# A change to a kernel

A Trainium2 kernel in raw Bass. Each change is traced through the code before it is run; then its result is given, and at the end why.

## The inputs

From the reference program:

~~~python
D_MODEL = 2048
BATCH = 1
SEQ = 256
DEPTH = 1
HEAD_DIM = 64
N_Q_HEADS = 16
N_KV_HEADS = 4
ATTN_WIDTH = N_Q_HEADS * HEAD_DIM
KV_WIDTH = N_KV_HEADS * HEAD_DIM
WINDOW = 128
BLOCK = 128
RWKV_HEAD = 64
N_RWKV_HEADS = 16
RWKV_WIDTH = N_RWKV_HEADS * RWKV_HEAD
DECAY_LORA = 64
AAA_LORA = 64
MV_LORA = 32
GATE_LORA = 160
RWKV_GN_EPS = 64e-5
ATTN_COLS = ATTN_WIDTH + 2 * KV_WIDTH
SHIFT_WIDTH = 3 * RWKV_WIDTH + DECAY_LORA + AAA_LORA + GATE_LORA
IN_WIDTH = ATTN_COLS + SHIFT_WIDTH + 2 * D_MODEL
N_GROUPS = 4
EXPERTS_PER_GROUP = 8
N_EXPERTS = N_GROUPS * EXPERTS_PER_GROUP
TOP_K = 2
EXPERT_HIDDEN = D_MODEL // 4
MOE_BLOCK = 128
NORM_EPS = 1e-5
kernel_name = "hybrid_swa_rwkv7_hmoe"
~~~

The reference program's inputs, by name, type and shape:

~~~text
x: float32 [1, 256, 2048]
attn_norm_w: float32 [1, 2048]
w_in: float32 [1, 2048, 8992]
shift_mix: float32 [1, 3360]
attn_sinks: float32 [1, 16]
rwkv_w0: float32 [1, 1024]
rwkv_w_up: float32 [1, 64, 1024]
rwkv_a0: float32 [1, 1024]
rwkv_a_up: float32 [1, 64, 1024]
rwkv_g_up: float32 [1, 160, 1024]
rwkv_k_k: float32 [1, 1024]
rwkv_k_a: float32 [1, 1024]
rwkv_r_k: float32 [1, 16, 64]
rwkv_ln_w: float32 [1, 1024]
rwkv_ln_b: float32 [1, 1024]
vres_down: float32 [0, 2048, 32]
vres_mix: float32 [0, 32]
vres_up: float32 [0, 32, 1024]
vres_v0: float32 [0, 1024]
w_branch_a: float32 [1, 1024, 2048]
w_branch_b: float32 [1, 1024, 2048]
w_out: float32 [1, 2048, 2048]
ffn_norm_w: float32 [1, 2048]
router_group_w: float32 [1, 2048, 4]
router_group_b: float32 [1, 4]
router_expert_w: float32 [1, 2048, 32]
router_expert_b: float32 [1, 32]
expert_w_gate: float32 [1, 32, 2048, 512]
expert_w_up: float32 [1, 32, 2048, 512]
expert_w_down: float32 [1, 32, 512, 2048]
final_norm_w: float32 [2048]
~~~

## The kernel

This version passes the check below. Parts that the changes do not touch are left out, as marked.

~~~python
import concourse.bass as bass
from concourse import mybir
from contextlib import ExitStack
F32 = mybir.dt.float32
F32R = mybir.dt.float32r
I32 = mybir.dt.int32
ALU = mybir.AluOpType
ACT = mybir.ActivationFunctionType
AX = mybir.AxisListType
P = 128
TOK = 256
TT = TOK // P
D = 2048
KT = D // P
# ... lines 15 to 18 left out
HALVES = 2
# ... lines 20 to 30 left out
LORA_W = 2 * LORA + GLORA
GA0 = LORA0 + LORA_W
# ... lines 33 to 37 left out
SLOT = 4096
RING = 4
# ... lines 40 to 43 left out
_at = 0
for _name, _n in VEC_ROWS:
# ... lines 46 to 51 left out
_at = 0
for _name, _n in CONST_COLS:
# ... lines 54 to 56 left out
def constants():
# ... lines 58 to 73 left out
    lv = [(t < x) & (t // (2 * b) == x // (2 * b)) & (t // b != x // b) for b in (1, 2, 4, 8, 16, 32)]
# ... lines 75 to 101 left out
def hybrid_layer(nc, a, out):
    with ExitStack() as ctx:
# ... lines 104 to 106 left out
        def S(name):
            if name not in sems:
                sems[name] = ctx.enter_context(nc.semaphore(name))
            return sems[name]
        ring = sb("ring", [P, RING, SLOT])
# ... lines 112 to 130 left out
        ps = ctx.enter_context(nc.psum_tensor("ps", [P, 8, 512], F32))
        def over(stack, name, shape, dt=F32R):
            return stack.enter_context(nc.sbuf_tensor(name, shape, dt))
        with ExitStack() as early:
            over(early, "below_w", [P, 15104], F32)
            w3 = [over(early, f"w_{x}", [P, 3, 1024]) for x in ("hi", "lo")]
            w1 = [over(early, f"w4_{x}", [P, 1, 1024]) for x in ("hi", "lo")]
# ... lines 138 to 143 stand in the diff
            n_hi, n_lo = (over(late, f"n_{x}", [P, KT, TOK]) for x in ("hi", "lo"))
            over(late, "below_v", [P, 25344 - 20480], F32)
            v3 = [over(late, f"v_{x}", [P, 3, 1024]) for x in ("hi", "lo")]
        arena = sb("arena", [P, 17152 + 15360])
        def C(name, n=None, at=0):
            w = dict(CONST_COLS)[name]
# ... lines 150 to 154 left out
        def A(at, n):
            return arena[:, at:at + n]
# ... lines 157 to 160 left out
        HT, ZB, LZ0, LW0, AT0, T0 = 0, 4096, 10240, 11008, 15104, 17152
        hT = A(HT, 4096).rearrange("p (k t) -> p k t", k=KT)
        zT = A(ZB, 6144).rearrange("p (c t) -> p c t", c=24)
        lz = A(LZ0, 768).rearrange("p (c t) -> p c t", c=3)
        wua, g1w, g2w, w0row = (A(LW0 + 1024 * i, 1024) for i in range(4))
# ... lines 166 to 173 stand in the diff
        probsT = U(2, 2).rearrange("p (b h q) -> p b h q", b=2, h=8)
        qT = U(4, 2).rearrange("p (c t) -> p c t", c=8)
        kTa = A(T0 + 6144, 512).rearrange("p (c t) -> p c t", c=2)
        vA = A(T0 + 6656, 512).rearrange("p (a c) -> p a c", a=TT)
        gates = [[A(8192 + 1024 * (2 * b + g), 1024).rearrange("p (a n) -> p a n", a=TT) for g in range(2)] for b in range(2)]
# ... lines 179 to 185 stand in the diff
        YS = A(27392, 512)
        GC, UC = A(27904, 512), A(28416, 512)
        OH = A(28928, 256)
        OHW = A(29184, 256)
        CTB = A(29440, 256)
        SGT = A(29696, 128)
        HIDT = A(29824, 128)
# ... lines 193 to 200 left out
        def cols(c0, half, w):
            return w_in[:, c0:c0 + w].rearrange("(k p) n -> p k n", p=P)[:, 8 * half:8 * half + 8, :]
        def slot(n, w=512):
            return ring[:, n % RING, 0:8 * w].rearrange("p (k n) -> p k n", k=8)
        def pieces(b):
            return [(w1[x][:, 0, :] if b == 3 else w3[x][:, b, :]) for x in range(2)]
        def hf(x, k, t0=0, n=TOK):
            return (h_hi, h_lo)[x][:, k, t0:t0 + n]
# ... lines 209 to 212 left out
        PRODUCTS = ((0, 0), (0, 1), (1, 0))
        UZ, UQ, UL, UM, UO = 48, 24, 6, 32, 32
        GD = 3
        UG = 8 * GD
        UX = UQ + UL + UG
# ... lines 218 to 239 left out
        def v_piece(x):
            c = x // 4
            s = c % RING if x < UM else c % 2
            return s, ring[:, s, 1024 * (x % 4):1024 * (x % 4) + 1024]
        def q_buffer(x):
            return x % 3, 4 + UZ + x - 2 if x >= 3 else 4 + UZ - 4 + x + 1
        NZ = 0
# ... lines 247 to 258 stand in the diff
                return A(12288 if p else 0, EW)
            return ring[:, 2:4, :].rearrange("p s n -> p (s n)") if p == 1 else ring[:, 0:2, :].rearrange("p s n -> p (s n)")
        def second_up(i):
            return FW if i == 0 else place(4)[:, 2048 * (i - 1):2048 * i]
        assert NM % RING == 0 and NO % RING == 0
# ... lines 264 to 274 left out
        def _(sp):
            def load(n, dst, src, turn=0, per=0):
                if per or n >= RING:
                    sp.wait_ge(S("chunk_used"), turn * per + (n - RING + 1))
                sp.dma_start(dst, src).then_inc(S(f"slot_full{n % RING}"), 16)
            xv = a["x"][0].rearrange("(a p) d -> p a d", p=P)
            sp.dma_start(cst[:, 0:256], a["consts"][:, 0:256]).then_inc(S("ident_in"), 16)
            for t in range(TT):
                sp.dma_start(x_raw[:, t, :], xv[:, t, :]).then_inc(S(f"x_in{t}"), 16)
            zc = w_in.rearrange("(k p) n -> p k n", p=P)
            for c in range(4):
                load(NZ + c, slot(NZ + c), cols(Z0 + 512 * (c // 2), c % 2, 512))
            with sp.Fori(1, 3) as i:
                for c in range(4):
                    b, h = divmod(c, 2)
                    load(NZ + c, slot(NZ + c), zc[:, 8 * h:8 * h + 8, bass.ds(i * RW + (Z0 + 512 * b), 512)], turn=i, per=4)
            for c in range(6):
# ... lines 292 to 303 stand in the diff
                        sp.dma_start(rw[:, :, o:o + n], a[key][0].rearrange("(k p) n -> p k n", p=P)).then_inc(S("rw_in"), 16)
            wo = a["w_out"][0].rearrange("(k p) n -> p k n", p=P)
            eg = a["expert_w_gate"][0].rearrange("e (p k) h -> p e (k h)", p=P)
# ... lines 307 to 313 stand in the diff
                if 2 <= c < 6:
# ... lines 315 to 321 stand in the diff
            def uload(i, expert, last_group=False):
                w = (eg, eu, ed)[i % 3][:, bass.ds(expert, 1), :].rearrange("p e n -> p (e n)")
                if last_group and i >= UPG - 3:
                    for ev, o, n in zip((("place1", "slot_full2"), ("slot_full0", "slot_full1", "up_last"),
                                         ("place3", "down_third", "down_last"))[i - UPG + 3],
                                        (0, SLOT, SLOT + 2048), (SLOT, 2048 if i >= UPG - 2 else SLOT, 2048)):
                        sp.dma_start(place(i)[:, o:o + n], w[:, o:o + n]).then_inc(S(ev), 16)
# ... lines 329 to 335 stand in the diff
            sp.wait_ge(S("lg_ps"), 1)
            sp.dma_start(second_up(0), eu[:, 1, 0:2048]).then_inc(S("place0"), 16)
            for r in range(1, 4):
                sp.wait_ge(S("g0_rows"), r)
                sp.dma_start(second_up(r), eu[:, 1, 2048 * r:2048 * r + 2048]).then_inc(S("place0"), 16)
            for i in range(5, UPG):
                sp.wait_ge(S("unit_used"), i - 3)
                uload(i, i // 3)
            with sp.Fori(1, GROUPS - 1) as g:
                experts = [sp.snap(g * GE + j) for j in range(GE)]
                for i in range(UPG):
                    sp.wait_ge(S("unit_used"), g * UPG + (i - 3))
                    uload(i, experts[i // 3])
            for i in range(UPG):
                sp.wait_ge(S("unit_used"), (GROUPS - 1) * UPG + (i - 3))
                uload(i, NEXP - GE + i // 3, True)
            def store_out(turn):
                for n in range(2 * TT):
                    t, h = divmod(n, 2)
                    sp.wait_ge(S("fin"), 2 * TT * turn + n + 1)
# ... lines 356 to 358 left out
            over = sp.value_load(flag[0:1, 0:1], min_val=0, max_val=1)
            store_out(0)
            sp.wait_ge(S("stored"), 32 * TT)
            with sp.If(over > 0):
                sp.wait_ge(S("unit_used"), UPG * GROUPS)
                with sp.Fori(0, NEXP) as e:
                    sp.wait_ge(S("fb_dn_ps"), e * 2 + 1)
                    for s in range(4):
                        w = (eg if s < 2 else eu)[:, bass.ds(e, 1), SLOT * (s % 2):SLOT * (s % 2) + SLOT]
                        sp.dma_start(ring[:, s, :], w.rearrange("p e n -> p (e n)")).then_inc(S("fb_up_in"), 16)
                    sp.wait_ge(S("fb_up_used"), e + 1)
# ... lines 370 to 374 left out
                sp.wait_ge(S("stored"), 64 * TT)
        @block.gpsimd
        def _(pool):
# ... lines 378 to 380 left out
            for dst, src in ((sink[:, :], a["attn_sinks"][0].partition_broadcast(P)), (wua[0:64, :], a["rwkv_w_up"][0]),
                             (wua[64:128, :], a["rwkv_a_up"][0]), (g1w[:, :], a["rwkv_g_up"][0, 0:128, :]),
                             (g2w[0:32, :], a["rwkv_g_up"][0, 128:160, :]), (w0row[0:1, :], a["rwkv_w0"]),
                             (rbias[:, 0:4], a["router_group_b"][0].partition_broadcast(P)),
# ... lines 385 to 391 stand in the diff
                        pool.wait_ge(S("v1_ps"), 10 * hh + 2 * (lv - 1))
# ... lines 393 to 398 stand in the diff
            for nb in range(4):
                if nb == 2:
                    pool.dma_start(x_sb[:, :, :], a["x"][0].rearrange("(a p) d -> p a d", p=P)).then_inc(S("x2_in"), 16)
# ... lines 402 to 409 left out
        def _(pe):
            mm = nc.tensor.matmul
            def full(n, turn=0, per=0):
                pe.wait_ge(S(f"slot_full{n % RING}"), turn * (16 * per // RING) + 16 * (n // RING + 1))
# ... lines 414 to 442 left out
            def unit(buf, out, ks, start, stop):
                hi, lo = pieces(buf)
# ... lines 445 to 460 left out
            for x in range(UQ):
# ... lines 462 to 479 left out
                last.then_inc(S("w_used"), 1)
            pe.wait_ge(S("qk_done"), 8)
            for y in range(UL):
                h, t = divmod(y, 3)
                m = (128, 128, 32)[t]
                pe.wait_ge(S("w_lo"), UZ + UQ + y + 1)
                hi, lo = pieces(q_buffer(UQ + y)[0])
# ... lines 487 to 490 left out
                last.then_inc(S("w_used"), 1)
            for y in range(UG):
# ... lines 493 to 495 left out
                pe.wait_ge(S("w_lo"), UZ + UQ + UL + y + 1)
                hi, lo = pieces(q_buffer(UQ + UL + y)[0])
                for t in range(TT):
                    for i in range(2):
                        for p, (w, v) in enumerate(PRODUCTS):
# ... lines 501 to 523 stand in the diff
            pe.wait_ge(S("qk_done"), 10)
            pe.wait_ge(S("va_done"), 2)
            pe.wait_ge(S("gate_out"), 4)
            for u in range(4):
                n, hg = divmod(u, 2)
                if u:
                    pe.wait_ge(S("pv_done"), u)
                for j in range(4):
                    for hp in range(2):
                        r = slice(64 * hp, 64 * hp + 64)
# ... lines 534 to 540 stand in the diff
                for kb in range(n + 1):
# ... lines 542 to 548 stand in the diff
                    kv = 2 * hg + hp
                    o = ps[64 * (j % 2):64 * (j % 2) + 64, 0, 128 * (2 * hp + j // 2):128 * (2 * hp + j // 2) + 128]
# ... lines 551 to 557 stand in the diff
            pairs = [(cp, hp, ci, j) for ci in range(2) for j in range(4) for hp in range(2) for cp in range(2)]
# ... lines 559 to 564 left out
            for hh in range(HALVES):
# ... lines 566 to 575 left out
                for j in range(HJ):
                    t = j // 2
                    if j % 2 == 0:
                        wl = mm(ps[:, t, :], lz[0:64, 0, 128 * t:128 * t + 128], wua[0:64, hc:hc + 512], start=True, stop=False)
                    else:
                        wl = mm(ps[:, t, :], C("ones")[0:1, :], w0row[0:1, hc:hc + 512], start=False, stop=True)
                    al = mm(ps[:, 2 + j // 2, 256 * (j % 2):256 * (j % 2) + 256],
# ... lines 583 to 589 stand in the diff
                        for cp in range(2):
# ... lines 591 to 597 left out
                pe.wait_ge(S("a_done"), hh + 1)
# ... lines 599 to 617 stand in the diff
                for cp, hp, ci, j in pairs:
# ... lines 619 to 624 left out
                for cp, hp, ci, j in pairs:
                    r, q, c = slice(64 * hp, 64 * hp + 64), slice(64 * cp, 64 * cp + 64), 2 * ci + cp
# ... lines 627 to 633 stand in the diff
                    r, q, c = slice(64 * hp, 64 * hp + 64), slice(64 * cp, 64 * cp + 64), 2 * ci + cp
# ... lines 635 to 637 left out
                for cp, hp, ci, j in pairs:
                    r = slice(64 * hp, 64 * hp + 64)
# ... lines 640 to 646 stand in the diff
                        last = tp(ps[:, ci, 128 * j:128 * j + 128], BT[:, j, 128 * ci:128 * ci + 128])
# ... lines 648 to 659 left out
                for lv in range(1, 6):
                    pe.wait_ge(S("ltm_done"), 5 * hh + lv)
                    pe.wait_ge(S("x_done"), 10 * hh + 2 * lv)
                    for cp, hp, ci, j in pairs:
                        q = slice(64 * cp, 64 * cp + 64)
                        last = mm(ps[across(cp, hp), hp, 256 * ci + 64 * j:256 * ci + 64 * j + 64], blk(U(6), hp, ci, j)[q],
# ... lines 666 to 672 stand in the diff
                    pe.wait_ge(S("v1_done"), 10 * hh + 2 * lv)
                    pe.wait_ge(S("xt_done"), 12 * hh + 2 * lv)
                    if lv < 5:
# ... lines 676 to 681 left out
                    for hp in range(2):
                        for cp, ci, j in quads:
                            w = across(cp, hp)
# ... lines 685 to 700 stand in the diff
                def nA(hp, ci, j):
# ... lines 702 to 706 left out
                for cp, hp, ci, j in pairs:
# ... lines 708 to 720 stand in the diff
                    y = ps[across(cp, hp), hp, o]
# ... lines 722 to 729 left out
                for c in (1, 2):
                    ci, cp = divmod(c, 2)
                    if c > 1:
                        pe.wait_ge(S("s_done"), 2 * hh + c - 1)
                    for j in range(HJ):
                        for hp in range(2):
                            r = slice(64 * hp, 64 * hp + 64)
                            o = 512 * cp + 256 * ci + 64 * j
# ... lines 738 to 744 stand in the diff
                    for j in range(HJ):
                        for hp in range(2):
                            r = slice(64 * hp, 64 * hp + 64)
# ... lines 748 to 754 stand in the diff
                    mm(o, g1w[:, hc + 128 * j:hc + 128 * j + 128], lz[:, 1, :], start=True, stop=False)
# ... lines 756 to 758 left out
                for j in range(HJ):
                    for ci in range(2):
# ... lines 761 to 769 stand in the diff
                        for p, (w, x) in enumerate(PRODUCTS):
# ... lines 771 to 857 left out
            def experts(g, first, last_group):
# ... lines 859 to 876 left out
                for j in range(GE):
# ... lines 878 to 888 left out
                    if new:
                        gate_rows(0, 3).then_inc(S("g0_rows"), 1)
                        pe.wait_ge(S("g0_rows"), 4)
                        pe.sem_inc(S("unit_used"), 1)
                    else:
                        landed(3 * j)
                        pe.wait_ge(S("gc_done"), g * 4 + j)
# ... lines 896 to 902 stand in the diff
                        first_scatter()
                    def up_wave(i):
                        if last_expert and i != 1:
                            ev, count = (("slot_full0", SLOT_LOADS), None, ("slot_full1", SLOT_LOADS), ("up_last", 0))[i]
                            pe.wait_ge(S(ev), count + 16)
# ... lines 908 to 971 left out
            over = pe.value_load(flag[0:1, 0:1], min_val=0, max_val=1)
# ... lines 973 to 1005 left out
        def _(act):
# ... lines 1007 to 1076 left out
            def lora_out(t):
                m = (128, 128, 32)[t]
                act.wait_ge(S("z_done"), 4 + 24)
                act.wait_ge(S("w_used"), 4 + UZ + UQ + 3 + t + 1)
                f(zs[0:m, t, :], ps[0:m, 4 + t, TOK:2 * TOK], ACT.Copy).then_inc(S("z_rest"), 1)
                act.wait_ge(S("zs_done"), 5 + 24 + t + 1)
                f(lz[0:m, t, :], zs[0:m, t, :], ACT.Copy, scale=omm[0:m, t:t + 1]).then_inc(S("za_done"), 1)
            gate_tile = [0]
            def gate_out():
                q = gate_tile[0]
                gate_tile[0] += 1
                b, t = divmod(q, 2)
# ... lines 1089 to 1095 stand in the diff
                    .then_inc(S("gate_out"), 1)
                act.wait_ge(S("gate_out"), q + 1)
                act.dma_start(gate_d[:, t, 512 * b:512 * b + 512], gtmp[:, t, :]).then_inc(S(f"gate_stored{t}"), 16)
            for x in range(UX + LAG):
                if x < UX:
                    n, src, shape = q_piece(x)
                    if x % 4 == 0 and x < UQ or x in (UQ, UQ + 3) or x >= UQ + UL and (x - UQ - UL) % 4 == 0:
                        act.wait_ge(S(f"slot_full{n % RING}"), 16 * (n // RING + 1))
                    buf, used = q_buffer(x)
                    act.wait_ge(S("w_used"), used)
                    f(shape(pieces(buf)[0]), src, ACT.Copy).then_inc(S("w_hi"), 1)
# ... lines 1107 to 1111 left out
                elif e == UQ - 1:
                    act.wait_ge(S("w_used"), 4 + UZ + UQ)
                    for t in range(TT):
                        f(vA[:, t, :], ps[:, 2 + t, 0:KV_W], ACT.Copy, scale=rstd[:, 4 + t:5 + t]).then_inc(S("va_done"), 1)
                elif UQ + 3 <= e < UQ + UL:
                    lora_out(e - UQ - 3)
                elif e >= UQ + UL and (e - UQ - UL) % 8 == 7:
# ... lines 1119 to 1121 left out
                    gate_out()
# ... lines 1123 to 1126 left out
            def v_hi(y):
# ... lines 1128 to 1154 stand in the diff
                act.wait_ge(S("half_ps"), half_at("a", hh))
                for j in range(HJ):
                    last = f(U(5)[:, 256 * j:256 * j + 256], ps[:, 2 + j // 2, 256 * (j % 2):256 * (j % 2) + 256],
                             ACT.Sigmoid, bias=vec("a0", HJ * hh + j))
# ... lines 1159 to 1166 stand in the diff
                    for dst, w, sgn in ((8, 0, 1.0), (9, 0, -1.0), (10, 1, 1.0)):
# ... lines 1168 to 1173 stand in the diff
                def blocks(ap, w):
# ... lines 1175 to 1186 stand in the diff
                f(U(4, 2).rearrange("p (g x) -> p g x", g=16)[:, :, 0:64],
                  ps[:, 2:4, :].rearrange("p b (g x) -> p (b g) x", g=8), ACT.Copy).then_inc(S("mv_done"), 1)
                for lv in range(1, 6):
                    for hp in range(2):
                        act.wait_ge(S("v1_ps"), 10 * hh + 2 * (lv - 1) + hp + 1)
                        if lv > 1:
                            act.wait_ge(S("wt_ps"), 10 * hh + 2 * (lv - 2) + hp + 1)
# ... lines 1194 to 1214 stand in the diff
                    f(m_hi[:, 0:4, :], yT[:, 0:4, :], ACT.Copy).then_inc(S("m_hi_done"), 1)
                    v_hi(1)
                    v_hi(2)
            act.wait_ge(S("y_done"), HALVES)
            assert gate_tile[0] == 16
            f(m_hi[:, 4:8, :], yT[:, 4:8, :], ACT.Copy).then_inc(S("m_hi_done"), 1)
            def n_hi_out(nb):
                for t in range(TT):
                    o, i = n_block(nb, t)
                    act.wait_ge(S("mtr_ps"), TT * nb + t + 1)
                    f(n_hi[o], i, ACT.Copy).then_inc(S("n_hi_done"), 1)
# ... lines 1226 to 1258 left out
            over = act.value_load(flag[0:1, 0:1], min_val=0, max_val=1)
# ... lines 1260 to 1307 left out
        def _(dve):
# ... lines 1309 to 1332 left out
            dve.sem_inc(S("w_used"), 4)
# ... lines 1334 to 1379 left out
            def z_lo(x, i):
                n, src = z_piece(x)
                hi, lo = (o.rearrange("p (k n) -> p k n", k=8) for o in pieces(x % 4))
                dve.wait_ge(S("w_hi"), i * 16 + (x + 1))
                v.tensor_tensor(lo, src, hi.bitcast(F32), ALU.subtract).then_inc(S("w_lo"), 1)
                if x % 4 == 3:
                    dve.wait_ge(S("w_lo"), i * 16 + (x + 1))
                    dve.sem_inc(S("chunk_used"), 1)
# ... lines 1388 to 1430 left out
            for x in range(UX + LAG):
                if x < UX:
                    n, src, shape = q_piece(x)
                    hi, lo = (shape(o) for o in pieces(q_buffer(x)[0]))
                    dve.wait_ge(S("w_hi"), UZ + x + 1)
                    v.tensor_tensor(lo, src, hi.bitcast(F32), ALU.subtract).then_inc(S("w_lo"), 1)
                    if x % 4 == 3 and x < UQ or x in (UQ + 2, UQ + 5) or x >= UQ + UL and (x - UQ - UL) % 4 == 3:
                        dve.wait_ge(S("w_lo"), UZ + x + 1)
                        dve.sem_inc(S("chunk_used"), 1)
# ... lines 1440 to 1451 left out
            for u in range(4):
                n, hg = divmod(u, 2)
                w = 128 * (n + 1)
                sc = ps[:, 0:4, :].rearrange("p b (j k) -> p (b j) k", j=2)
# ... lines 1456 to 1474 left out
            def v_lo(y):
                hi, lo = late_pieces(y % 3)
# ... lines 1477 to 1480 left out
                    dve.sem_inc(S("chunk_used"), 1)
# ... lines 1482 to 1484 left out
            for hh in range(HALVES):
# ... lines 1486 to 1533 left out
                mt = ps[:, 0:4, :].rearrange("p b (g w x) -> p (b g) w x", g=4, w=2)
# ... lines 1535 to 1588 left out
                v.tensor_tensor(g16(U(5)), g16(Y), rep(gn[:, 0, :], 64), ALU.subtract).then_inc(S("yc_done"), 1)
# ... lines 1590 to 1752 left out
            over = dve.value_load(flag[0:1, 0:1], min_val=0, max_val=1)
# ... lines 1754 to 1848 left out
def kernel(**inputs):
# ... lines 1850 to 1858 left out
    for key, arr in arrays.items():
        aps[key[3:]] = nc.dram_tensor(key, arr.shape, _mybir.dt.from_np(arr.dtype), kind="ExternalInput").ap()
# ... lines 1861 to 1864 left out
~~~

## The check

Each version is built for the chip and then run in the instruction-level simulator with its race detector on. The run must end, and the outputs must be finite and agree with the reference within bounds. A version can fail by a data race, a semaphore race, a deadlock, NaN or inf, wrong values, a read of memory that it has not written, or a refusal by the build. The simulator fills memory that was never written with NaN and refuses most reads of bytes that still belong to an earlier tile.

## Change 1, to the kernel above

~~~diff
--- before.py
+++ after.py
@@ -138,6 +138,8 @@
             over(early, "below_h", [P, 1024], F32)
             h2 = over(early, "h_both", [P, KT, 2, TOK])
             h_hi, h_lo = (h2[:, :, x, :] for x in range(2))
+        with ExitStack() as mid:
+            f4 = [over(mid, f"f_{x}", [P, 4, 512]) for x in ("hi", "lo")]
         with ExitStack() as late:
             m_hi, m_lo = (over(late, f"m_{x}", [P, KT, TOK]) for x in ("hi", "lo"))
             over(late, "below_n", [P, 4096], F32)
@@ -166,8 +168,10 @@
         attnT = A(AT0, 2048).rearrange("p (c t) -> p c t", c=8)
         yT = zT[:, 16:24, :]
         def U(i, n=1):
+            if i >= 7:
+                return ring[:, 2:4, :].rearrange("p s n -> p (s n)")[:, 1024 * (i - 7):1024 * (i - 7 + n)]
             return A(T0 + 1024 * i, 1024 * n)
-        x_sb = U(4, 4).rearrange("p (a d) -> p a d", a=TT)
+        x_sb = A(T0 + 4096, 4096).rearrange("p (a d) -> p a d", a=TT)
         x_raw = A(ZB, 4096).rearrange("p (a d) -> p a d", a=TT)
         junk = U(0, 4).rearrange("p (a d) -> p a d", a=TT)
         probs = U(0, 2).rearrange("p (h k) -> p h k", h=8)
@@ -179,7 +183,7 @@
         hfn = A(8192, 4096).rearrange("p (a d) -> p a d", a=TT)
         fout = A(0, 4096).rearrange("p (a d) -> p a d", a=TT)
         hfT = A(8192, 4096).rearrange("p (k t) -> p k t", k=KT)
-        rw = U(14)[:, 0:576].rearrange("p (k n) -> p k n", k=KT)
+        rw = A(T0 + 14336, 576).rearrange("p (k n) -> p k n", k=KT)
         junk3 = A(20480, 512)
         sspart = rs[:, 1100:1108]
         XS = A(25344, 2048).rearrange("p (k s) -> p k s", k=KT)
@@ -247,12 +251,45 @@
         NQ = NZ + 12
         NL = NQ + 6
         NG = NL + 2
+        NF = NG + 2 * GD
         NM = NG + 16
         NO = NM + 8
         NE = NO + 8
+        UF = (8 - GD) * KT
+        F0 = UZ + UX
         UPG = 3 * GE
         EW = 2 * SLOT
-        SLOT_LOADS = 16 * (NO // RING + 4)
+        def slot_of(n):
+            return n % RING if n < NF else (n - NF) % 2 if n < NM else (n - NM) % RING
+        def landed_by(n):
+            return 16 * sum(slot_of(i) == slot_of(n) for i in range(n + 1))
+        SLOT_LOADS = landed_by(NM + 4) + 64
+        SLOT2_LOADS = landed_by(NM + 6)
+        FILL_U = ((13, 2, 1), (13, 2, 1), (22, 3, 1), (22, 3, 1))
+        FILL_H = (dict(wl=1, ks=1, vtr=3, bon=12, l=3, mt=1, v1=(1, 1, 1, 1, 1), ua=2, s=1, yy=6, end=7),
+                  dict(wl=1, ks=1, vtr=3, bon=10, l=3, mt=1, v1=(1, 1, 1, 1, 1), ua=2, s=1, yy=5, end=0))
+        FILLS, _n = {}, 0
+        for _u, _row in enumerate(FILL_U):
+            for _at, _c in zip(("sc", "pt", "pv"), _row):
+                FILLS[_u, _at] = (_n, _n + _c)
+                _n += _c
+        for _hh, _row in enumerate(FILL_H):
+            for _at in ("wl", "ks", "vtr", "bon", "l", "mt"):
+                FILLS[f"h{_hh}", _at] = (_n, _n + _row[_at])
+                _n += _row[_at]
+            for _lv in range(1, 6):
+                FILLS[f"h{_hh}", f"v{_lv}"] = (_n, _n + _row["v1"][_lv - 1])
+                _n += _row["v1"][_lv - 1]
+            for _at, _c in (("ua", _row["ua"]), ("s1", _row["s"]), ("s2", _row["s"]), ("yy", _row["yy"]), ("end", _row["end"])):
+                FILLS[f"h{_hh}", _at] = (_n, _n + _c)
+                _n += _c
+        assert _n == 2 * UF, _n
+        def f_src(y):
+            return ring[:, slot_of(NF + y // 8), 512 * (y % 8):512 * (y % 8) + 512]
+        def f_pieces(y):
+            return [f4[x][:, y % 4, :] for x in range(2)]
+        def pieces_after(key):
+            return min(UF, FILLS[key][1] // 2 + 4)
         def place(n):
             p = n % 4
             if p % 2 == (p > 1):
@@ -292,12 +329,21 @@
                 load(NQ + c, slot(NQ + c), cols(512 * (c // 2), c % 2, 512))
             for h in range(2):
                 load(NL + h, slot(NL + h, LORA_W), cols(LORA0, h, LORA_W))
-            for c in range(16):
+            for c in range(2 * GD):
                 load(NG + c, slot(NG + c), cols(GA0 + 512 * (c // 2), c % 2, 512))
+            for c in range(2 * GD, 16):
+                n = NG + c
+                sp.wait_ge(*((S("chunk_used"), NF - 1 + n - NF) if n < NF + 2 else (S("w_lo"), F0 + 8 * (n - 1 - NF))))
+                sp.dma_start(ring[:, slot_of(n), :].rearrange("p (k n) -> p k n", k=8), cols(GA0 + 512 * (c // 2), c % 2, 512))\
+                    .then_inc(S(f"slot_full{slot_of(n)}"), 16)
             wa = a["w_branch_a"][0].rearrange("(k p) n -> p k n", p=P)
             wb = a["w_branch_b"][0].rearrange("(k p) n -> p k n", p=P)
             for c in range(8):
-                load(NM + c, slot(NM + c), (wa, wb)[c % 2][:, :, 512 * (c // 2):512 * (c // 2) + 512])
+                if c == 2:
+                    sp.wait_ge(S("yc_done"), HALVES)
+                sp.wait_ge(*((S("w_lo"), F0 + UF - 8 + 8 * min(c, 1)) if c < 4 else (S("chunk_used"), NF + c - 3)))
+                sp.dma_start(ring[:, c % RING, :].rearrange("p (k n) -> p k n", k=8),
+                             (wa, wb)[c % 2][:, :, 512 * (c // 2):512 * (c // 2) + 512]).then_inc(S(f"slot_full{c % RING}"), 16)
                 if c == 4:
                     sp.wait_ge(S("y_done"), HALVES)
                     for o, n, key in ((0, 4, "router_group_w"), (4, 32, "router_expert_w")):
@@ -307,7 +353,7 @@
             eu = a["expert_w_up"][0].rearrange("e (p k) h -> p e (k h)", p=P)
             ed = a["expert_w_down"][0].rearrange("e (p k) n -> p e (k n)", p=P)
             for c in range(8):
-                sp.wait_ge(S("chunk_used"), NM + 5 + c if c < 2 else NO + c - 1)
+                sp.wait_ge(S("chunk_used"), NF + 5 + c if c < 2 else NF + 8 + c - 1)
                 sp.dma_start(ring[:, c % 2, :].rearrange("p (k n) -> p k n", k=8),
                              wo[:, 8 * (c % 2):8 * (c % 2) + 8, 512 * (c // 2):512 * (c // 2) + 512])\
                     .then_inc(S(f"slot_full{c % 2}"), 16)
@@ -315,7 +361,7 @@
                     if c == 2:
                         sp.wait_ge(S("v_used"), UM)
                     if c == 4:
-                        sp.wait_ge(S("chunk_used"), NO)
+                        sp.wait_ge(S("chunk_used"), NF + 8)
                     w = eg if c < 4 else eu
                     sp.dma_start(place(c // 2 - 1)[:, SLOT * (c % 2):SLOT * (c % 2) + SLOT], w[:, 0, SLOT * (c % 2):SLOT * (c % 2) + SLOT])\
                         .then_inc(S(f"place{c // 2 - 1}"), 16)
@@ -329,7 +375,7 @@
                 else:
                     sp.dma_start(place(i), w).then_inc(S(f"place{i % 4}"), 16)
             for h in range(2):
-                sp.wait_ge(S("chunk_used"), NE - 1 + h)
+                sp.wait_ge(S("chunk_used"), NF + 16 - 1 + h)
                 sp.dma_start(place(2)[:, SLOT * h:SLOT * h + SLOT], ed[:, 0, SLOT * h:SLOT * h + SLOT]).then_inc(S("place2"), 16)
             sp.wait_ge(S("v_used"), UM + UO)
             uload(3, 1)
@@ -385,7 +431,15 @@
                              (rbias[:, 4:36], a["router_expert_b"][0].partition_broadcast(P))):
                 pool.dma_start(dst, src).then_inc(S("small_in"), 16)
             pool.wait_ge(S("const_in"), 16)
+            f_at = [0]
+            def f_lo(upto):
+                for y in range(f_at[0], max(upto, f_at[0])):
+                    hi, lo = f_pieces(y)
+                    pool.wait_ge(S("w_hi"), F0 + y + 1)
+                    pool.tensor_tensor(lo, f_src(y), hi.bitcast(F32), ALU.subtract).then_inc(S("w_lo"), 1)
+                f_at[0] = max(upto, f_at[0])
             for hh in range(HALVES):
+                f_lo(pieces_after((f"h{hh}", "bon")))
                 pool.wait_ge(S("lt_done"), hh + 1)
                 for lv in range(1, 6):
                     if lv > 1:
@@ -393,6 +447,8 @@
                     pool.tensor_tensor(U(6).rearrange("p (g x) -> p g x", g=16),
                                        U(8).rearrange("p (g x) -> p g x", g=16),
                                        tile16(C("lvlT", 64, 64 * lv)), ALU.mult).then_inc(S("ltm_done"), 1)
+                    f_lo(pieces_after((f"h{hh}", "mt" if lv == 1 else f"v{lv - 1}")))
+            f_lo(UF)
             pool.wait_ge(S("m_lo_done"), 3)
             for t in range(TT):
                 pool.wait_ge(S(f"gate_stored{t}"), 16 * 8)
@@ -501,23 +557,21 @@
                             last = mm(ps[:, GD_BANK[b] + t, :], hf(v, 2 * n + i, 128 * t, 128), (hi, lo)[w][:, 512 * i:512 * i + 512],
                                       start=n == 0 and i == 0 and p == 0, stop=n == 7 and i == 1 and p == 2)
                 last.then_inc(S("w_used"), 1)
-            gate_part = [2 * GD * KT]
-            def gate_mm(count):
-                for m in range(gate_part[0], gate_part[0] + count):
-                    tile, k = divmod(m, KT)
-                    b, t = divmod(tile, TT)
-                    n = NG + 2 * b + k // 8
-                    if k == 0 and tile >= 2 * GD + 2:
-                        pe.wait_ge(S("gate_out"), tile - 1)
-                    if k % 8 == 0:
-                        full(n)
-                    last = mm(ps[:, 6 + tile % 2, :], hT[:, k, 128 * t:128 * t + 128], slot(n)[:, k % 8, :],
-                              start=k == 0, stop=k == KT - 1)
-                    if t and k % 8 == 7:
-                        last.then_inc(S("chunk_used"), 1)
+            def gate_mm(key):
+                for m in range(*FILLS[key]):
+                    y, t = divmod(m, TT)
+                    b, k = divmod(y, KT)
+                    if t == 0:
+                        pe.wait_ge(S("w_lo"), F0 + y + 1)
+                    if k == 0 and b:
+                        pe.wait_ge(S("gate_out"), 2 * (GD + b - 1) + t + 1)
+                    for p, (w, v) in enumerate(PRODUCTS):
+                        last = mm(ps[:, 6 + t, :], hf(v, k, 128 * t, 128), f_pieces(y)[w],
+                                  start=k == 0 and p == 0, stop=k == KT - 1 and p == 2)
+                    if t:
+                        last.then_inc(S("w_used"), 1)
                     elif k == KT - 1:
                         last.then_inc(S("gate_ps"), 1)
-                gate_part[0] += count
             sc = ps[:, 0:4, :].rearrange("p b (j k) -> p (b j) k", j=2)
             pt = [ps[:, 4:6, :].rearrange("p b (h q) -> p (b h) q", h=4),
                   ps[:, 2:4, :].rearrange("p b (h q) -> p (b h) q", h=4)]
@@ -534,7 +588,7 @@
                         last = mm(sc[:, 4 * hp + j, 0:128 * (n + 1)], qT[r, 4 * hg + j, 128 * n:128 * n + 128],
                                   kTa[r, hg, 0:128 * (n + 1)], start=True, stop=True)
                 last.then_inc(S("sc_ps"), 1)
-                gate_mm((10, 10, 17, 17)[u])
+                gate_mm((u, "sc"))
                 if u == 0:
                     pe.wait_ge(S("gate_out"), 2 * GD)
                 pe.wait_ge(S("pr_done"), u + 1)
@@ -542,7 +596,7 @@
                     for h in range(8):
                         last = tp(pt[kb][:, h, :], probs[:, h, 128 * kb:128 * kb + 128])
                 last.then_inc(S("pt_ps"), 1)
-                gate_mm((2, 2, 3, 3)[u])
+                gate_mm((u, "pt"))
                 pe.wait_ge(S("pt_done"), (1, 2, 4, 6)[u])
                 for h in range(8):
                     hp, j = divmod(h, 4)
@@ -551,7 +605,7 @@
                     for kb in range(n + 1):
                         last = mm(o, vA[:, kb, 64 * kv:64 * kv + 64], probsT[:, kb, h, :], start=kb == 0, stop=kb == n)
                 last.then_inc(S("pv_ps"), 1)
-                gate_mm(1)
+                gate_mm((u, "pv"))
             def blk(ap, hp, ci, j, w=64):
                 o = w * (8 * hp + 4 * ci + j)
                 return ap[:, o:o + w]
@@ -583,7 +637,7 @@
                             wua[64:128, hc + 128 * j:hc + 128 * j + 128], lz[64:128, 0, :], start=True, stop=True)
                 wl.then_inc(S("half_ps"), 1)
                 al.then_inc(S("half_ps"), 1)
-                gate_mm(1)
+                gate_mm((f"h{hh}", "wl"))
                 pe.wait_ge(S("sg_done"), hh + 1)
                 for j in range(HJ):
                     for t in range(TT):
@@ -599,19 +653,19 @@
                 for b in range(2):
                     last = mm(ps[:, 2 + b, :], C("blk"), U(7)[:, 512 * b:512 * b + 512], start=True, stop=True)
                 last.then_inc(S("half_ps"), 1)
-                gate_mm(1)
+                gate_mm((f"h{hh}", "ks"))
                 pe.wait_ge(S("nrm_done"), hh + 1)
                 for ci in range(2):
                     for j in range(HJ):
                         last = tp(ps[:, 2 + ci, 128 * j:128 * j + 128], yT[:, HJ * hh + j, 128 * ci:128 * ci + 128])
                 last.then_inc(S("half_ps"), 1)
-                gate_mm(3)
+                gate_mm((f"h{hh}", "vtr"))
                 pe.wait_ge(S("rk_done"), hh + 1)
                 pe.wait_ge(S("P_done"), hh + 1)
                 for b in range(2):
                     last = mm(ps[:, 4 + b, :], C("blk"), U(12)[:, 512 * b:512 * b + 512], start=True, stop=True)
                 last.then_inc(S("half_ps"), 1)
-                gate_mm(11)
+                gate_mm((f"h{hh}", "bon"))
                 def tk(ap, c):
                     return ap[:, 64 * c:64 * c + 64]
                 pe.wait_ge(S("arbk"), hh + 1)
@@ -627,7 +681,7 @@
                     last = mm(ps[q, 2 + 2 * hp + ci, 128 * j:128 * j + 128], tk(BT[r, j, :], c),
                               AR[r, j, :, 64 * c:64 * c + 64], start=True, stop=True)
                 last.then_inc(S("half_ps"), 1)
-                gate_mm(3)
+                gate_mm((f"h{hh}", "l"))
                 pe.wait_ge(S("x0_done"), hh + 1)
                 pe.wait_ge(S("lt_done"), hh + 1)
                 for cp, hp, ci, j in pairs:
@@ -640,7 +694,7 @@
                     last = mm(ps[across(cp, hp), 4 + hp, 256 * ci + 64 * j:256 * ci + 64 * j + 64],
                               tk(AR[r, j, 0, :], 2 * ci + cp), C("ident")[r, 64 * hp:64 * hp + 64], start=True, stop=True)
                 last.then_inc(S("half_ps"), 1)
-                gate_mm(2)
+                gate_mm((f"h{hh}", "mt"))
                 pe.wait_ge(S("mt_done"), hh + 1)
                 for ci in range(2):
                     for j in range(HJ):
@@ -666,7 +720,7 @@
                                   blk(U(12), hp, ci, j)[q], start=True, stop=True)
                         if (cp, ci, j) == (1, 1, HJ - 1):
                             last.then_inc(S("v1_ps"), 1)
-                    gate_mm(2 if lv == 1 else 1)
+                    gate_mm((f"h{hh}", f"v{lv}"))
                     if lv == 1:
                         pe.wait_ge(S("mv_done"), hh + 1)
                         pe.wait_ge(S("kt_done"), hh + 1)
@@ -685,16 +739,13 @@
                             last = mm(ps[w, 4 + hp, 256 * ci + 64 * j:256 * ci + 64 * j + 64], blk(U(14), hp, ci, j)[w],
                                       blk(U(13), hp, ci, j)[w], start=True, stop=True)
                         last.then_inc(S("wt_ps"), 1)
-                    if 1 < lv < 4:
-                        gate_mm(1)
-                gate_mm(1)
                 pe.wait_ge(S("xt_done"), 12 * hh + 12)
                 for cp, hp, ci, j in pairs:
                     q, w = slice(64 * cp, 64 * cp + 64), across(cp, hp)
                     last = mm(ps[q, 2 + 2 * hp + ci, 128 * j:128 * j + 128], blk(U(13), hp, ci, j)[w],
                               blk(MVA, hp, ci, j, 128)[w], start=True, stop=True)
                 last.then_inc(S("half_ps"), 1)
-                gate_mm(2)
+                gate_mm((f"h{hh}", "ua"))
                 pe.wait_ge(S("ua_done"), hh + 1)
                 def nU(hp, ci, j):
                     return blk(UA, hp, ci, j, 128)[:, 0:64]
@@ -708,13 +759,11 @@
                     q, r, o = slice(64 * cp, 64 * cp + 64), slice(64 * hp, 64 * hp + 64), slice(256 * ci + 64 * j, 256 * ci + 64 * j + 64)
                     last = mm(ps[r, 2 + cp, o], nA(hp, ci, j)[q], blk(U(2), hp, ci, j)[q], start=True, stop=True)
                 last.then_inc(S("half_ps"), 1)
-                gate_mm(1)
                 for cp, hp, ci, j in pairs:
                     q, r, o = slice(64 * cp, 64 * cp + 64), slice(64 * hp, 64 * hp + 64), slice(256 * ci + 64 * j, 256 * ci + 64 * j + 64)
                     mm(ps[r, 4 + cp, o], blk(U(3), hp, ci, j)[q], blk(U(7), hp, ci, j)[q], start=True, stop=False)
                     last = mm(ps[r, 4 + cp, o], blk(U(2), hp, ci, j)[q], nU(hp, ci, j)[q], start=False, stop=True)
                 last.then_inc(S("half_ps"), 1)
-                gate_mm(1)
                 pe.wait_ge(S("rb_done"), hh + 1)
                 for cp, hp, ci, j in pairs:
                     q, o = slice(64 * cp, 64 * cp + 64), slice(256 * ci + 64 * j, 256 * ci + 64 * j + 64)
@@ -738,7 +787,7 @@
                             last = mm(ps[r, 4, 256 * (c - 1) + 64 * j:256 * (c - 1) + 64 * j + 64], U(10)[r, o:o + 64], state(c, hp, j),
                                       start=True, stop=True)
                     last.then_inc(S("s_ps"), 1)
-                    gate_mm(1)
+                    gate_mm((f"h{hh}", f"s{c}"))
                 pe.wait_ge(S("s_done"), 2 * hh + 2)
                 for c in (1, 2, 3):
                     ci, cp = divmod(c, 2)
@@ -748,7 +797,7 @@
                             last = mm(ps[across(cp, hp), 2 + hp, 256 * ci + 64 * j:256 * ci + 64 * j + 64],
                                       tk(AR[r, j, 1, :], c), state(c, hp, j), start=True, stop=True)
                 last.then_inc(S("half_ps"), 1)
-                gate_mm(6)
+                gate_mm((f"h{hh}", "yy"))
                 pe.wait_ge(S("y0_done"), hh + 1)
                 for j in range(HJ):
                     o = ps[:, 4 + j // 2, 256 * (j % 2):256 * (j % 2) + 256]
@@ -761,9 +810,7 @@
                         last = tp(ps[:, j // 2, 256 * (j % 2) + 128 * ci:256 * (j % 2) + 128 * ci + 128],
                                   U(4)[:, 512 * ci + 128 * j:512 * ci + 128 * j + 128])
                 last.then_inc(S("half_ps"), 1)
-                if hh == 0:
-                    gate_mm(8)
-            assert gate_part[0] == 16 * KT
+                gate_mm((f"h{hh}", "end"))
             def late_unit(left, buf, bank, ks, start, stop):
                 for t in range(TT):
                     for n, k in enumerate(ks):
@@ -896,7 +943,7 @@
                         for i in range(4):
                             if last_expert and i == 2:
                                 first_scatter()
-                                pe.wait_ge(S("slot_full2"), SLOT_LOADS - 48)
+                                pe.wait_ge(S("slot_full2"), SLOT2_LOADS + 16)
                             last = gate_rows(j, i)
                         last.then_inc(S("unit_used"), 1)
                     if not (new or last_expert):
@@ -1089,7 +1136,7 @@
                 if b < GD:
                     act.wait_ge(S("w_used"), 4 + UZ + UQ + UL + 8 * b + 8)
                 else:
-                    act.wait_ge(*((S("chunk_used"), NG + 2 * b + 2) if t else (S("gate_ps"), b + 1 - GD)))
+                    act.wait_ge(*((S("w_used"), 4 + F0 + KT * (b - GD + 1)) if t else (S("gate_ps"), b - GD + 1)))
                 if q >= 2:
                     act.wait_ge(S(f"gate_stored{t}"), 16 * b)
                 f(gtmp[:, t, :], ps[:, GD_BANK[b] + t if b < GD else 6 + t, :], ACT.Sigmoid, scale=rstd[:, 4 + t:5 + t])\
@@ -1128,27 +1175,45 @@
                 s, src = v_piece(y)
                 if y % 4 == 0:
                     c = y // 4
-                    act.wait_ge(S(f"slot_full{s}"), 16 * (NM // RING + (c // RING + 1 if y < UM else 3 + (c - 8) // 2)))
+                    act.wait_ge(S(f"slot_full{s}"), landed_by(NM + c) if y < UM else landed_by(NM + 4 + s) + 16 * ((c - 8) // 2 + 1))
                 if y >= 3:
                     act.wait_ge(S("v_used"), y - 2)
                 f(late_pieces(y % 3)[0], src, ACT.Copy).then_inc(S("v_hi"), 1)
+            f_at = [0]
+            def f_hi(upto):
+                for y in range(f_at[0], max(upto, f_at[0])):
+                    if y % 8 == 0:
+                        act.wait_ge(S(f"slot_full{slot_of(NF + y // 8)}"), landed_by(NF + y // 8))
+                    if y >= 4:
+                        act.wait_ge(S("w_used"), 4 + F0 + y - 3)
+                    f(f_pieces(y)[0], f_src(y), ACT.Copy).then_inc(S("w_hi"), 1)
+                f_at[0] = max(upto, f_at[0])
+            act.wait_ge(S("h_lo_done"), 8)
+            f_hi(4)
             for u in range(4):
                 n, hg = divmod(u, 2)
                 w = 128 * (n + 1)
-                if u:
+                if u == 2:
                     gate_out()
+                    gate_out()
+                if u == 3:
+                    f_hi(2 * KT + 4)
+                    gate_out()
+                    gate_out()
+                f_hi(pieces_after((u, "sc")) - (3, 3, 5, 5)[u])
                 act.wait_ge(S("sm_done"), u + 1)
                 f(probs[:, :, 0:w], probs[:, :, 0:w], ACT.Exp).then_inc(S("ex_done"), 1)
                 f(aes[:, :], aes[:, :], ACT.Exp).then_inc(S("ex_done"), 1)
-                if u == 3:
-                    gate_out()
+                f_hi(pieces_after((u, "sc")))
                 act.wait_ge(S("pt_ps"), u + 1)
                 for kb in range(n + 1):
                     f(probsT[:, kb, :, :], ps[:, 4 - 2 * kb:6 - 2 * kb, :].rearrange("p b (h q) -> p (b h) q", h=4),
                       ACT.Copy).then_inc(S("pt_done"), 1)
+                f_hi(pieces_after((u, "pt")))
                 act.wait_ge(S("pv_ps"), u + 1)
                 f(attnT[:, 4 * hg:4 * hg + 4, 128 * n:128 * n + 128], ps[:, 0, :].rearrange("p (c q) -> p c q", c=4),
                   ACT.Copy).then_inc(S("pv_done"), 1)
+                f_hi(pieces_after((u, "pv")))
             for hh in range(HALVES):
                 act.wait_ge(S("half_ps"), half_at("wl", hh))
                 f(U(4).rearrange("p (b n) -> p b n", b=2), ps[:, 0:2, :], ACT.Sigmoid).then_inc(S("sg_done"), 1)
@@ -1159,8 +1224,13 @@
                 last.then_inc(S("a_done"), 1)
                 act.wait_ge(S("kkr_done"), hh + 1)
                 f(U(7), U(6), ACT.Square).then_inc(S("sq_done"), 1)
+                f_hi(pieces_after((f"h{hh}", "wl")))
+                if hh == 1:
+                    gate_out()
+                    gate_out()
                 act.wait_ge(S("half_ps"), half_at("ks", hh))
                 f(U(11).rearrange("p (b n) -> p b n", b=2), ps[:, 2:4, :], ACT.Sqrt).then_inc(S("nrm_done"), 1)
+                f_hi(pieces_after((f"h{hh}", "ks")))
                 act.wait_ge(S("half_ps"), half_at("cum", hh))
                 for cp in range(2):
                     cum = ps[:, 4 - 4 * cp:6 - 4 * cp, :].rearrange("p b (g w n) -> p (b g) w n", g=4, w=2)
@@ -1168,6 +1238,7 @@
                         last = f(U(dst).rearrange("p (g c n) -> p g c n", g=8, c=2)[:, :, cp, :], cum[:, :, w, :], ACT.Exp,
                                  scale=sgn * DECAY_C)
                 last.then_inc(S("P_done"), 1)
+                f_hi(pieces_after((f"h{hh}", "vtr")))
                 def byhead(dst, banks, ev):
                     f(dst, ps[:, banks:banks + 2, :].rearrange("p b (j h x) -> p (b j) h x", j=4, h=2), ACT.Copy)\
                         .then_inc(S(ev), 1)
@@ -1175,12 +1246,18 @@
                     return ap.rearrange("p (h g x) -> p g h x", h=2, g=8, x=w)
                 act.wait_ge(S("half_ps"), half_at("vtr", hh))
                 byhead(blocks(U(7), 64), 2, "vt2_done")
-                gate_out()
+                if hh == 0:
+                    f_hi(3 * KT + 4)
+                    gate_out()
+                    gate_out()
+                f_hi(pieces_after((f"h{hh}", "bon")))
+                f_hi(pieces_after((f"h{hh}", "l")))
                 act.wait_ge(S("half_ps"), half_at("at", hh))
                 f(U(4, 2).rearrange("p (g x) -> p g x", g=16)[:, :, 64:128],
                   ps[:, 4:6, :].rearrange("p b (g x) -> p (b g) x", g=8), ACT.Copy).then_inc(S("at_done"), 1)
                 act.wait_ge(S("half_ps"), half_at("bt", hh))
                 byhead(blocks(U(2), 64), 0, "bt_done")
+                f_hi(pieces_after((f"h{hh}", "mt")))
                 act.wait_ge(S("half_ps"), half_at("kt", hh))
                 byhead(blocks(U(3), 64), 4, "kt_done")
                 act.wait_ge(S("half_ps"), half_at("mv", hh))
@@ -1194,21 +1271,22 @@
                         else:
                             act.wait_ge(S("xt_done"), 12 * hh + 2)
                         f(U(14)[:, 512 * hp:512 * hp + 512], ps[:, hp, :], ACT.Copy).then_inc(S("v1_done"), 1)
-                    if lv == 4 - hh:
-                        gate_out()
+                    f_hi(pieces_after((f"h{hh}", f"v{lv}")))
                 act.wait_ge(S("half_ps"), half_at("ua", hh))
                 f(U(12, 2).rearrange("p (b n) -> p b n", b=4), ps[:, 2:6, :], ACT.Copy, scale=-1.0)\
                     .then_inc(S("ua_done"), 1)
+                f_hi(pieces_after((f"h{hh}", "ua")))
                 act.wait_ge(S("half_ps"), half_at("y0", hh))
                 f(U(8).rearrange("p (b n) -> p b n", b=2), ps[:, 0:2, :], ACT.Copy).then_inc(S("y0_done"), 1)
+                f_hi(pieces_after((f"h{hh}", "s2")) + 1)
                 act.wait_ge(S("yc_done"), hh + 1)
                 f(U(4), U(5), ACT.Square).then_inc(S("ysq_done"), 1)
                 act.wait_ge(S("var_done"), hh + 1)
                 f(gn[:, 1, :], gn[:, 1, :], ACT.Sqrt).then_inc(S("gsd_done"), 1)
-                if hh == 0:
+                f_hi(pieces_after((f"h{hh}", "end")))
+                if hh == 1:
+                    act.wait_ge(S("w_used"), 4 + F0 + UF)
                     gate_out()
-                else:
-                    act.wait_ge(S("chunk_used"), NG + 16)
                     f(m_hi[:, 8:16, :], attnT, ACT.Copy).then_inc(S("m_hi_done"), 1)
                     v_hi(0)
                     gate_out()
~~~

### Trace

1. Hunks in order.
- `mid` adds `f4` (hi, lo, [P,4,512]) at the arena base.
- `U(i>=7)` moves to ring slots 2,3; `x_sb` and `rw` keep their raw addresses.
- New: NF, `slot_of`, `landed_by`, the fill tables.
- SP: gate chunks past 2*GD go to slots 0,1 gated by w_lo; M, O and expert waits are renumbered.
- Pool gains `f_lo`.
- PE `gate_mm` takes three F32R products, banks 6 and 7, and increments w_used and gate_ps.
- The expert slot count changes.
- ACT gains `f_hi`, and its `gate_out` calls move.

2. Addresses in floats. Early: 15104 + 6144 + 2048 + 1024 = 24320, so `h2` is 24320..32512, which is exactly old U(7)..U(14). The arena ends at 17152 + 15360 = 32512. `f4` takes 0..4096, which is hT. U(7..14) now needs 8192 floats, and slots 2,3 hold 2*4096. x_sb is 21248..25344, rw 31488..32064, kTa and vA 23296..24320. The new gates read `hf`, so h2 must live until the last fill.

3. Does `f4` overwrite a live hT? The new gate matmul reads `hf`, and the old one, which read hT, is removed. ACT runs `act.wait_ge(S("h_lo_done"), 8)` before `f_hi(4)`, and Pool follows through w_hi. The writer of h_lo_done is left out; its name and count fit the last read of hT.

4. Who overwrites h2 or f4 too early? m_hi (0..4096) and v3 (25344..31488) come after `act.wait_ge(S("w_used"), 4 + F0 + UF)`, the last fill matmul. rw is loaded after SP's chunk_used NF+1, which follows v_hi and v_lo and therefore that same wait; y_done comes on top. x_sb comes after m_lo_done. All are ordered.

5. Ring. NQ=12, NL=18, NG=20, NF=26, NM=36. Slots 2,3 last hold chunks 22 and 23, consumed in the UG loop before attention and hence before the halves write U(7). F chunk 26: slot 0, waits chunk_used 25 (chunk 24 freed). Chunk 27: waits 26. Chunk 28: w_lo F0+8, so all eight pieces of chunk 26 have been read by both ACT and Pool. Chunk 35: w_lo F0+64, freeing chunk 33. M c=0 waits F0+72 (chunk 34), c=1 F0+80. c=2 waits yc_done 2 before overwriting U(7..14).
Is any of U(7..14) read after yc? Printed readers afterwards use U(4) and U(5). The old code let v_hi(0), v_hi(1) and v_hi(2) overwrite U(8..10) after var_done, so those were dead near there. The remaining DVE lines are left out.

6. Counters. PE no longer increments chunk_used for gates, so it reaches 26 = NF before M. O waits: NF+5 for slot 0 (M chunk 4), NF+6 for slot 1, then NF+9 for c=2 (O chunk 0). Place(1) waits NF+8. Good.
landed_by: slot 0 has 7 + 5 loads, then M 0 at 208 and M 4 at 224; SLOT_LOADS = 288 after four O loads. Slot 1 is the same. Slot 2: 6 + 2 loads = 128, so the wait is 144, where the old one was 192 = 11 loads + 1. It agrees.

7. w_lo now has two writers. Can Pool's increment stand in for a missing DVE one? F0 = 48 + 54 = 102. Pool waits w_hi ≥ 103, which ACT raises only after its UX loop. The six gate_outs there (16 minus the ten outside) include b=2, which waits w_used 4+48+24+6+24 = 106, every UX unit on PE, each of which waited w_lo. DVE's increments are therefore in before Pool's first.

8. Fill schedule. UF=80; sums 84 + 43 + 33 = 160. Piece y goes to buffer y%4; ACT for y≥4 waits w_used 4+F0+y-3, so piece y-4 has been used. Pool's lo write inherits that through w_hi. pieces_after(key) = end//2+4, whose last piece needs piece end//2-1 used, by the end of that key's fill.
- u0: PE m 0..12 needs 7 pieces; ACT gives 10-3=7 before sm_done, and sm_done does not need the fill.
- u2: m=32 needs gate_out 7. Block 0 ended at m=31 in (1,pv), and ACT does two gate_outs first. ACT gives 26; m=53 needs 27, which comes after exp, while pr_done comes from DVE.
- u3: f_hi(36) needs piece 31 (m=63), inside (3,sc) 58..79, fed by the 33 already made. Then gate_outs release m=64.

9. Halves. h0 bon is m 89..100: f_hi(52) needs piece 47 (m=95), then the gate_outs release m=96. P_done and vt2_done were issued earlier. l: f_hi(56) needs m=103, in 101..103, before ACT owes `at`. v1: 57 needs m=105, present. `f_hi(s2 + 1)` = 62 needs piece 57 (m=115), in yy 114..119; y0_done has already been issued and yy needs only pieces through 59. End: 67 needs m=125, in 120..126.
h1: wl is m=127, closing block 3; ACT's gate_outs follow and release m=128 in ks. ua: 80 needs m=151, in 151..152. yy reaches 159.

10. Can Pool block the chain? h0 starts with f_lo(54), which ACT reaches in bon, and PE reaches ltm_done only later. After ltm(1) comes f_lo(56), already made by ACT at l. After ltm(2), f_lo(57) needs v1 of level 1, which needs only ltm 1. h1's f_lo(75) is reached before `at`. Final f_lo(UF) serves yy. No cycle shows.

11. PSUM. Bank 7 is now written in (0,sc), before `pe.wait_ge(S("gate_out"), 2 * GD)`; formerly only bank 6 was. Could b=2 of the early gates sit in 7? Tile t uses GD_BANK[b]+t, so bank 7 would mean base 6, and bank 6 was already being written there. b=0,1 are covered by gate_out 4. ACT reads bank 6 after gate_ps and bank 7 after w_used 4+F0+16(b-GD+1); the next block waits `2*(GD+b-1)+t+1`. The t=0 and t=1 groups lie in separate banks, so the Trainium skill's PSUM page, on one start clearing a whole bank's bits, does no harm here.

12. Arithmetic and legality. Piece y: column block 3+y//16, k=y%16, matching hf k. `PRODUCTS` pairs weight and activation as in the UG unit. Pool touches SBUF only, in an elementwise subtract. The GPSIMD page bars it from PSUM alone. gate_out count: 6+4+2+2+2 = 16, meeting the assert.

13. Forecast: nothing printed fails. The riskiest new access is M chunks 2,3 landing on U(7..14), closed by `sp.wait_ge(S("yc_done"), HALVES)`; residual risk lies in the left-out uses of U(7) and above. A pass is expected.

Verdict before the run: it passes the check (chance of passing: 77 in 100).

### Result

The version passed the check. It also gave the right result on a Trainium2 chip.

## Why change 1 passed

A near version failed with a semaphore race:

~~~text
SemaphoreRace: DVE (I-9203) increments semaphore 107:chunk_used from 36 to 37 and is not ordered after SP (I-151)'s wait for it >= 36, which can be met by Pool (I-604) (incremented it to 36) and also by this update: on hardware the wait may pass after either.
~~~

From that version to this one (the hunks that bear on the fault; 4 others are left out):

~~~diff
--- before.py
+++ after.py
@@ -342,5 +342,5 @@
                 if c == 2:
                     sp.wait_ge(S("yc_done"), HALVES)
-                sp.wait_ge(S("chunk_used"), NM - 1 + c if c < 2 else NM if c < 4 else NM + c - 3)
+                sp.wait_ge(*((S("w_lo"), F0 + UF - 8 + 8 * min(c, 1)) if c < 4 else (S("chunk_used"), NF + c - 3)))
                 sp.dma_start(ring[:, c % RING, :].rearrange("p (k n) -> p k n", k=8),
                              (wa, wb)[c % 2][:, :, 512 * (c // 2):512 * (c // 2) + 512]).then_inc(S(f"slot_full{c % RING}"), 16)
@@ -438,7 +438,4 @@
                     pool.wait_ge(S("w_hi"), F0 + y + 1)
                     pool.tensor_tensor(lo, f_src(y), hi.bitcast(F32), ALU.subtract).then_inc(S("w_lo"), 1)
-                    if y % 8 == 7:
-                        pool.wait_ge(S("w_lo"), F0 + y + 1)
-                        pool.sem_inc(S("chunk_used"), 1)
                 f_at[0] = max(upto, f_at[0])
             for hh in range(HALVES):
~~~

The easiest place to break was the handover of `chunk_used` from the gate chunks to the M chunks. In the near version Pool raised it with `pool.sem_inc(S("chunk_used"), 1)` after every eighth piece, and DVE raised it for M chunks.

With NM = 36, the near SP asked for 35 before M chunk 0 and for 36 before chunks 1, 2 and 3. Once chunk 0 has landed, ACT and DVE can work on it while SP still has a wait for 36 ahead. Pool's step to 36 and DVE's step to 37 then both satisfy that wait, which is what the message says. That DVE I-9203 releases M chunk 0 and that I-151 is one of those three waits is likely; the message names neither.

Now Pool no longer touches `chunk_used`. SP asks `S("w_lo"), F0 + UF - 8 + 8 * min(c, 1)`, that is 102 + 72 = 174, then 182. In the printed code only Pool raises `w_lo` above F0 = 102, so no DVE M-chunk release can meet those waits. From c = 4 SP waits for `NF + c - 3`, a count that the printed code now leaves to DVE.

The rule, from the message: a wait must not be satisfiable by a second engine's increment that is ordered neither after the wait nor after the increments that the wait counts.

The trace in hindsight. Recounted: 24320 and 32512 floats, 208, 224, 288, 128 and 144 on the slots, 84 + 43 + 33 = 160 fills, and the `f_hi` limits all hold.

Steps 6 and 7 carried the forecast: step 6 has PE leaving `chunk_used`, and step 7 asks whether Pool's increments of `w_lo` can stand in for DVE's. Neither asked the converse for `chunk_used`, whether a later DVE release could meet an earlier SP wait, which is where the near version failed; step 13 named slots 2 and 3 instead.

Steps 3 and 5 lean on left-out lines: the writer of `h_lo_done` and the late readers of U(7) and above. The pass settles these for this program in the simulator, and the chip's result was right.

To carry over. When a change gives one progress semaphore a second incrementing engine, check each wait near the handover for a later increment by the other engine that is ordered neither after that wait nor after the increments that the wait counts, even where every count is right.
